# Average pooling rewritten from tile pools to hand-placed buffers, a hardware loop and manual semaphores

A Trainium2 kernel in Tile, reviewed for correctness before it was run.

## The reference

~~~python
import numpy as np
def setup_inputs():
    return {
        "x": np.random.randn(64, 256, 8192).astype(np.float32),
        "kernel_size": 4,
        "stride": 4,
    }
def reference(x: np.ndarray, kernel_size: int, stride: int) -> np.ndarray:
    batch, channels, length = x.shape
    out_len = (length - kernel_size) // stride + 1
    output = np.zeros((batch, channels, out_len), dtype=np.float32)
    for i in range(out_len):
        start = i * stride
        output[:, :, i] = np.mean(x[:, :, start : start + kernel_size], axis=2)
    return output
import numpy as _np_drawn
_drawn = setup_inputs
def setup_inputs():
    _np_drawn.random.seed(22242034)
    return _drawn()
~~~

## The kernel before

This version passed the check below.

~~~python
from contextlib import ExitStack
import concourse.bass as bass
import concourse.tile as tile
from concourse import mybir
from concourse._compat import with_exitstack
FULL = 16384
PAIR = 2
SINGLE = 8
TAIL = (8192, 4608, 3584)
@with_exitstack
def kernel_body(
    ctx: ExitStack,
    tc: tile.TileContext,
    x: bass.AP,
    kernel_size: bass.AP,
    stride: bass.AP,
    out: bass.AP,
):
    nc = tc.nc
    K, S = int(kernel_size), int(stride)
    assert K == S == 4
    B, C, L = x.shape
    assert L % K == 0
    P = nc.NUM_PARTITIONS
    dt = x.dtype
    add, mult = mybir.AluOpType.add, mybir.AluOpType.mult
    xf = x.rearrange("b c l -> (b c l)")
    of = out.rearrange("b c l -> (b c l)")
    blocks = B * C * L // P // FULL
    assert blocks * P * FULL == B * C * L and sum(TAIL) == FULL and blocks % PAIR == 0
    M = FULL // K
    pin = ctx.enter_context(tc.tile_pool(name="xin", bufs=2))
    pout = ctx.enter_context(tc.tile_pool(name="res", bufs=2))
    def load(xt, a, w):
        src = xf[P * a : P * (a + w)].rearrange("(p m) -> p m", p=P)
        nc.sync.dma_start(out=xt, in_=src)
    def store(engine, o, a, n, m):
        dst = of[P * a : P * (a + n * m)].rearrange("(b p m) -> p b m", b=n, p=P)
        engine.dma_start(out=dst, in_=o.rearrange("p (b m) -> p b m", b=n))
    def sums(xt, o):
        w = xt.shape[1]
        nc.vector.tensor_tensor(out=xt[:, : w // 2], in0=xt[:, ::2], in1=xt[:, 1::2], op=add)
        nc.vector.tensor_tensor(
            out=o, in0=xt[:, : w // 2 : 2], in1=xt[:, 1 : w // 2 : 2], op=add
        )
    xs = {}
    end = blocks - 2
    xe = xf[P * end * FULL :].rearrange("(p m) -> p m", p=P)
    oe = of[P * end * M :].rearrange("(p m) -> p m", p=P)
    edges = [FULL + sum(TAIL[:i]) for i in range(len(TAIL) + 1)]
    pieces = list(zip(edges[:-1], edges[1:]))
    def fetch(i):
        xt = xs[i] = pin.tile([P, FULL], dt, name="xt")
        if i < end:
            load(xt[:, :], i * FULL, FULL)
        elif i == end:
            nc.sync.dma_start(out=xt[:, :], in_=xe[:, :FULL])
        else:
            for a, b in pieces:
                nc.sync.dma_start(out=xt[:, a - FULL : b - FULL], in_=xe[:, a:b])
    fetch(0)
    fetch(1)
    for i in range(blocks - 1):
        k = i % PAIR
        if k == 0:
            ot = pout.tile([P, PAIR * M], dt, name="ot")
        sums(xs.pop(i)[:, :], ot[:, k * M : (k + 1) * M])
        if i + 2 < blocks:
            fetch(i + 2)
        if i == end:
            nc.scalar.mul(ot[:, :M], ot[:, :M], 1.0 / K)
        elif k == PAIR - 1 or i < SINGLE:
            n = 1 if i < SINGLE else PAIR
            o = ot[:, (k + 1 - n) * M : (k + 1) * M]
            nc.scalar.mul(o, o, 1.0 / K)
            store(nc.scalar, o, (i + 1 - n) * M, n, M)
    xt = xs.pop(blocks - 1)
    for a, b in pieces:
        o = ot[:, a // K : b // K]
        sums(xt[:, a - FULL : b - FULL], o)
        if b == 2 * FULL:
            nc.vector.tensor_scalar(out=o, in0=o, scalar1=1.0 / K, scalar2=None, op0=mult)
        else:
            nc.scalar.mul(o, o, 1.0 / K)
        if a == FULL:
            nc.sync.dma_start(out=oe[:, : b // K], in_=ot[:, : b // K])
        else:
            nc.scalar.dma_start(out=oe[:, a // K : b // K], in_=o)
_INS = ['x', 'kernel_size', 'stride']
_OUTS = [((64, 256, 2048), 'float32')]
_NUMBERS = {'kernel_size': 4, 'stride': 4}
def kernel(**inputs):
    import numpy as _np
    import concourse.bacc as _bacc
    import concourse.tile as _tile
    from concourse import mybir as _mybir
    from concourse.bass_utils import run_bass_kernel_spmd as _run
    nc = _bacc.Bacc("TRN2", target_bir_lowering=False, num_devices=1)
    arrays, args = {}, []
    for name in _INS:
        if name in _NUMBERS:
            args.append(_NUMBERS[name])
            continue
        a = _np.ascontiguousarray(inputs[name])
        if a.dtype.kind in "iu":
            a = a.astype(_np.int64)
        arrays[f"in_{name}_dram"] = a
        args.append(nc.dram_tensor(f"in_{name}_dram", a.shape, _mybir.dt.from_np(a.dtype), kind="ExternalInput").ap())
    for i, (shape, dtype) in enumerate(_OUTS):
        dt = _mybir.dt.from_np(_np.dtype(dtype))
        args.append(nc.dram_tensor(f"out_{i}_dram", shape, dt, kind="ExternalOutput").ap())
    with _tile.TileContext(nc) as tc:
        kernel_body(tc, *args)
    r = _run(nc, [arrays], core_ids=[0])
    got = tuple(r.results[0][f"out_{i}_dram"] for i in range(len(_OUTS)))
    return got[0]
~~~

## The change

The kernel computes mean pooling with window and stride 4 by streaming 64 blocks of [128, 16384] through two input buffers and two paired result buffers. The rewrite leaves automatic scheduling and places loads on SP, pair sums on DVE, and scaling and stores on Activation. A 15-trip `nc.Fori` covers blocks 0 to 59, with consuming waits (`wait_ge(...).then_inc(sem, -n)`) so the same immediates serve on every trip. The last four blocks are unrolled, and the final block is cut into three pieces to shorten the tail.

~~~diff
--- before.py
+++ after.py
@@ -4,9 +4,9 @@
 from concourse import mybir
 from concourse._compat import with_exitstack
 FULL = 16384
 PAIR = 2
-SINGLE = 8
+ROUND = 2 * PAIR
 TAIL = (8192, 4608, 3584)
 @with_exitstack
 def kernel_body(
     ctx: ExitStack,
@@ -23,70 +23,96 @@
     assert L % K == 0
     P = nc.NUM_PARTITIONS
     dt = x.dtype
     add, mult = mybir.AluOpType.add, mybir.AluOpType.mult
-    xf = x.rearrange("b c l -> (b c l)")
-    of = out.rearrange("b c l -> (b c l)")
+    tc.close()
+    tc.compile()
+    M = FULL // K
     blocks = B * C * L // P // FULL
-    assert blocks * P * FULL == B * C * L and sum(TAIL) == FULL and blocks % PAIR == 0
-    M = FULL // K
-    pin = ctx.enter_context(tc.tile_pool(name="xin", bufs=2))
-    pout = ctx.enter_context(tc.tile_pool(name="res", bufs=2))
-    def load(xt, a, w):
-        src = xf[P * a : P * (a + w)].rearrange("(p m) -> p m", p=P)
-        nc.sync.dma_start(out=xt, in_=src)
-    def store(engine, o, a, n, m):
-        dst = of[P * a : P * (a + n * m)].rearrange("(b p m) -> p b m", b=n, p=P)
-        engine.dma_start(out=dst, in_=o.rearrange("p (b m) -> p b m", b=n))
-    def sums(xt, o):
-        w = xt.shape[1]
-        nc.vector.tensor_tensor(out=xt[:, : w // 2], in0=xt[:, ::2], in1=xt[:, 1::2], op=add)
-        nc.vector.tensor_tensor(
-            out=o, in0=xt[:, : w // 2 : 2], in1=xt[:, 1 : w // 2 : 2], op=add
+    loop = blocks - ROUND
+    assert blocks * P * FULL == B * C * L and blocks % ROUND == 0 and sum(TAIL) == FULL
+    xb = x.rearrange("b c l -> (b c l)").rearrange("(n p m) -> n p m", p=P, m=FULL)
+    ob = out.rearrange("b c l -> (b c l)").rearrange("(n p m) -> p n m", p=P, m=M)
+    xt0 = ctx.enter_context(nc.sbuf_tensor([P, FULL], dt))
+    xt1 = ctx.enter_context(nc.sbuf_tensor([P, FULL], dt))
+    ot0 = ctx.enter_context(nc.sbuf_tensor([P, PAIR * M], dt))
+    ot1 = ctx.enter_context(nc.sbuf_tensor([P, PAIR * M], dt))
+    xt, ot = [xt0, xt1], [ot0, ot1]
+    full = [nc.alloc_semaphore(f"full{k}") for k in range(2)]
+    piece = [nc.alloc_semaphore(f"piece{k}") for k in range(len(TAIL))]
+    free = nc.alloc_semaphore("free")
+    sums_done = nc.alloc_semaphore("sums_done")
+    scaled = nc.alloc_semaphore("scaled")
+    scaled_last = nc.alloc_semaphore("scaled_last")
+    stored = [nc.alloc_semaphore(f"stored{k}") for k in range(2)]
+    def take(engine, sem, n):
+        engine.wait_ge(sem, n).then_inc(sem, -n)
+    def load(i, k):
+        nc.sync.dma_start(out=xt[k][:, :], in_=xb[i]).then_inc(full[k], 16)
+    def sums(t, o, loaded, result_free=None):
+        w = t.shape[1]
+        pairs = nc.vector.tensor_tensor(out=t[:, : w // 2], in0=t[:, ::2], in1=t[:, 1::2], op=add)
+        pairs.wait_op(loaded, 16, "sem-ge").then_inc(loaded, -16)
+        nc.vector.drain()
+        if result_free is not None:
+            take(nc.vector, result_free, 16)
+        return nc.vector.tensor_tensor(
+            out=o, in0=t[:, : w // 2 : 2], in1=t[:, 1 : w // 2 : 2], op=add
         )
-    xs = {}
-    end = blocks - 2
-    xe = xf[P * end * FULL :].rearrange("(p m) -> p m", p=P)
-    oe = of[P * end * M :].rearrange("(p m) -> p m", p=P)
-    edges = [FULL + sum(TAIL[:i]) for i in range(len(TAIL) + 1)]
+    def scale(o, done):
+        take(nc.scalar, sums_done, 1)
+        nc.scalar.mul(o, o, 1.0 / K).then_inc(done, 1)
+    def pair(i, q, ahead):
+        for k in range(PAIR):
+            o = ot[q][:, k * M : (k + 1) * M]
+            sums(xt[k][:, :], o, full[k], stored[q] if k == 0 else None).then_inc(free, 1)
+            take(nc.sync, free, 1)
+            ahead(k)
+        nc.vector.drain().then_inc(sums_done, 1)
+        scale(ot[q][:, :], scaled)
+        take(nc.scalar, scaled, 1)
+        o = ot[q][:, :].rearrange("p (n m) -> p n m", n=PAIR)
+        nc.scalar.dma_start(out=ob[:, bass.ds(i, PAIR), :], in_=o).then_inc(stored[q], 16)
+    for k in range(2):
+        load(k, k)
+        nc.scalar.sem_inc(stored[k], 16)
+    edges = [sum(TAIL[:i]) for i in range(len(TAIL) + 1)]
     pieces = list(zip(edges[:-1], edges[1:]))
-    def fetch(i):
-        xt = xs[i] = pin.tile([P, FULL], dt, name="xt")
-        if i < end:
-            load(xt[:, :], i * FULL, FULL)
-        elif i == end:
-            nc.sync.dma_start(out=xt[:, :], in_=xe[:, :FULL])
+    xe, oe = xb[blocks - 1], ob[:, blocks - 1, :]
+    def ahead_of_last(k):
+        if k == 0:
+            load(blocks - 2, 0)
         else:
-            for a, b in pieces:
-                nc.sync.dma_start(out=xt[:, a - FULL : b - FULL], in_=xe[:, a:b])
-    fetch(0)
-    fetch(1)
-    for i in range(blocks - 1):
-        k = i % PAIR
-        if k == 0:
-            ot = pout.tile([P, PAIR * M], dt, name="ot")
-        sums(xs.pop(i)[:, :], ot[:, k * M : (k + 1) * M])
-        if i + 2 < blocks:
-            fetch(i + 2)
-        if i == end:
-            nc.scalar.mul(ot[:, :M], ot[:, :M], 1.0 / K)
-        elif k == PAIR - 1 or i < SINGLE:
-            n = 1 if i < SINGLE else PAIR
-            o = ot[:, (k + 1 - n) * M : (k + 1) * M]
-            nc.scalar.mul(o, o, 1.0 / K)
-            store(nc.scalar, o, (i + 1 - n) * M, n, M)
-    xt = xs.pop(blocks - 1)
-    for a, b in pieces:
-        o = ot[:, a // K : b // K]
-        sums(xt[:, a - FULL : b - FULL], o)
-        if b == 2 * FULL:
-            nc.vector.tensor_scalar(out=o, in0=o, scalar1=1.0 / K, scalar2=None, op0=mult)
+            for sem, (a, b) in zip(piece, pieces):
+                nc.sync.dma_start(out=xt[1][:, a:b], in_=xe[:, a:b]).then_inc(sem, 16)
+    engines = (mybir.EngineType.SP, mybir.EngineType.DVE, mybir.EngineType.Activation)
+    with nc.Fori(0, loop // ROUND, 1, engines=engines) as r:
+        for q in range(2):
+            i = r * ROUND + q * PAIR
+            pair(i, q, lambda k: load(i + (PAIR + k), k))
+    pair(loop, 0, ahead_of_last)
+    o = ot[1][:, :M]
+    sums(xt[0][:, :], o, full[0], stored[1])
+    nc.vector.drain().then_inc(sums_done, 1)
+    scale(o, scaled_last)
+    take(nc.sync, scaled_last, 1)
+    nc.sync.dma_start(out=ob[:, blocks - 2, :], in_=o).then_inc(stored[1], 16)
+    for sem, (a, b) in zip(piece, pieces):
+        o = ot[1][:, M + a // K : M + b // K]
+        sums(xt[1][:, a:b], o, sem)
+        if b == FULL:
+            nc.vector.drain()
+            means = nc.vector.tensor_scalar(
+                out=o, in0=o, scalar1=1.0 / K, scalar2=None, op0=mult
+            )
+            means.then_inc(scaled, 1)
         else:
-            nc.scalar.mul(o, o, 1.0 / K)
-        if a == FULL:
-            nc.sync.dma_start(out=oe[:, : b // K], in_=ot[:, : b // K])
-        else:
-            nc.scalar.dma_start(out=oe[:, a // K : b // K], in_=o)
+            nc.vector.drain().then_inc(sums_done, 1)
+            scale(o, scaled)
+        take(nc.scalar, scaled, 1)
+        nc.scalar.dma_start(out=oe[:, a // K : b // K], in_=o).then_inc(stored[1], 16)
+    take(nc.sync, stored[0], 16)
+    take(nc.sync, stored[1], 16 * (1 + len(TAIL)))
 _INS = ['x', 'kernel_size', 'stride']
 _OUTS = [((64, 256, 2048), 'float32')]
 _NUMBERS = {'kernel_size': 4, 'stride': 4}
 def kernel(**inputs):
~~~

## The check

The check is the build for the chip, then a run in the instruction-level simulator with its race detector on. The run must end, and the outputs must be finite and agree with the reference within bounds. The ways it can end:

A. it passes
B. a data race: two accesses to the same memory (SBUF, PSUM or DRAM) that nothing orders, a PSUM bank conflict among them
C. a semaphore race: a wait that different increments can meet, or an increment or clear that is not ordered with a wait and can change what the wait sees
D. deadlock or hang: instructions wait on each other for ever, whether the build finds the cycle, the simulator stops, or the run times out
E. NaN or inf turns up in an output or on the way
F. wrong values: finite, but they differ from the reference by more than the check allows
G. a read of memory that was never written or still holds another tile's data, or an access out of bounds
H. the build refuses the kernel: no space, an operand or instruction that the hardware rules do not allow, or a check of the builder such as low-precision accumulation
I. the chip stops the program with an error

## The review, before the run

**Space and indices.** Two inputs at 64 KiB and two results at 32 KiB make 192 KiB per partition. That is under the roughly 208 KiB the Trainium skill leaves usable ("SBUF — State Buffer"). `blocks` is 64 and `loop` is 60, so r runs 0 to 14. The last trip handles blocks 56 to 59 and prefetches 60 and 61. `pair(loop, 0, ahead_of_last)` then fetches 62 and the pieces of 63. No block is missed or loaded twice.

**Input buffers and `full[k]`.** The SP load adds 16. `pairs.wait_op(loaded, 16, "sem-ge").then_inc(loaded, -16)` consumes it. The reload waits on `free`, raised by the second add after `nc.vector.drain()`, so both the reads and the decrement precede the next DMA. Safe.

**In-place pair add.** Output j is written after inputs 2j and 2j+1 are read, as in the version that passed. A drain separates it from the dependent second add. Safe.

**`free` and `sums_done`.** DVE may run ahead and leave a count of 2. Each has one producer, its increments are in order across drains, and each has one consumer. A wait for 1 therefore always includes the oldest increment. Safe.

**`stored[q]`.** The 16 from `sem_inc` plus 15 loop stores feed 16 DVE takes on each `stored[q]`. For q=0 the last take is in the pair at block 60, and its store feeds SP's final take. For q=1 the last take is at block 62. The four final stores then add 64, matching `16 * (1 + len(TAIL))`. All four follow DVE's last take through `sums_done`. Safe.

**Result buffers.** DVE overwrites `ot[q]` only after its store has landed. Activation scales after `sums_done`, which is raised on a drain. Tail slices of `ot[1]` are disjoint. Every byte read has been written.

**`scaled_last`.** One Activation increment and one SP take, on its own semaphore. Safe.

**`scaled`: least trust.** In the loop this semaphore is private to Activation: `nc.scalar.mul(o, o, 1.0 / K).then_inc(done, 1)`, then `take(nc.scalar, scaled, 1)`. The wait is what holds the store until the multiply completes. A sequencer instruction waits only for dispatch of earlier work, as the Trainium skill says ("PSUM — Partial Sum Buffer").

In the tail a second producer appears. For the piece with `b == FULL`, DVE does `means.then_inc(scaled, 1)`. What orders that increment after Activation's earlier takes of `scaled`? For piece 2, DVE waits on `piece[2]`, raised by an SP load issued long before. It then runs its adds, a drain and the `tensor_scalar`. None of these waits on Activation's multiply for piece 1 or piece 0, nor on the multiply of the pair at block 60. DVE's last dependence on Activation is `stored[1]` from the pair at block 58.

So `scaled >= 1` for piece 1 can be met by its own multiply or by DVE's increment for piece 2. In the second case the store of piece 1 is issued while `mul` is still writing that slice. The final take would then consume the multiply's increment. The totals balance, so nothing hangs.

With likely timings the bad order does not occur. Piece 1's multiply covers 1152 elements, a little over 1 µs. DVE needs 1792 + 896 cycles of adds, about 2.8 µs, before the final scale. Values should come out right, but a detector working from ordering rather than observed time should object. A separate semaphore for `means`, as `scaled_last` already is for block 62, would remove the ambiguity.

**Other risks.** `tc.close()`, `tc.compile()`, negative increments and dynamic `xb[i]` depend on the builder accepting them. The numerics match the old kernel.

Chances: A 0.26, B 0.05, C 0.55, D 0.03, E 0.01, F 0.02, G 0.02, H 0.05, I 0.01.

Forecast: C

## The result

The version failed with a semaphore race.

~~~text
SemaphoreRace: DVE (I-225) increments semaphore 107:scaled from 0 to 1 and is not ordered after Activation (I-194)'s wait for it >= 1, which can be met by Activation (I-193) (incremented it to 1) and also by this update: on hardware the wait may pass after either.
~~~

## The repair

A later version passed the same check. Against the failing version:

~~~diff
--- before.py
+++ after.py
@@ -40,7 +40,6 @@
     full = [nc.alloc_semaphore(f"full{k}") for k in range(2)]
     piece = [nc.alloc_semaphore(f"piece{k}") for k in range(len(TAIL))]
     free = nc.alloc_semaphore("free")
-    sums_done = nc.alloc_semaphore("sums_done")
     scaled = nc.alloc_semaphore("scaled")
     scaled_last = nc.alloc_semaphore("scaled_last")
     stored = [nc.alloc_semaphore(f"stored{k}") for k in range(2)]
@@ -48,30 +47,35 @@
         engine.wait_ge(sem, n).then_inc(sem, -n)
     def load(i, k):
         nc.sync.dma_start(out=xt[k][:, :], in_=xb[i]).then_inc(full[k], 16)
-    def sums(t, o, loaded, result_free=None):
-        w = t.shape[1]
-        pairs = nc.vector.tensor_tensor(out=t[:, : w // 2], in0=t[:, ::2], in1=t[:, 1::2], op=add)
-        pairs.wait_op(loaded, 16, "sem-ge").then_inc(loaded, -16)
+    def scale(o, done):
         nc.vector.drain()
-        if result_free is not None:
-            take(nc.vector, result_free, 16)
-        return nc.vector.tensor_tensor(
-            out=o, in0=t[:, : w // 2 : 2], in1=t[:, 1 : w // 2 : 2], op=add
-        )
-    def scale(o, done):
-        take(nc.scalar, sums_done, 1)
-        nc.scalar.mul(o, o, 1.0 / K).then_inc(done, 1)
+        means = nc.vector.tensor_scalar(out=o, in0=o, scalar1=1.0 / K, scalar2=None, op0=mult)
+        means.then_inc(done, 1)
     def pair(i, q, ahead):
         for k in range(PAIR):
-            o = ot[q][:, k * M : (k + 1) * M]
-            sums(xt[k][:, :], o, full[k], stored[q] if k == 0 else None).then_inc(free, 1)
+            take(nc.vector, full[k], 16)
+            if k == 0:
+                take(nc.vector, stored[q], 16)
+            nc.vector.tensor_reduce(
+                out=ot[q][:, k * M : (k + 1) * M],
+                in_=xt[k][:, :].rearrange("p (m k) -> p m k", k=K),
+                op=add,
+                axis=mybir.AxisListType.X,
+            ).then_inc(free, 1)
             take(nc.sync, free, 1)
             ahead(k)
-        nc.vector.drain().then_inc(sums_done, 1)
         scale(ot[q][:, :], scaled)
         take(nc.scalar, scaled, 1)
         o = ot[q][:, :].rearrange("p (n m) -> p n m", n=PAIR)
         nc.scalar.dma_start(out=ob[:, bass.ds(i, PAIR), :], in_=o).then_inc(stored[q], 16)
+    def sums(t, o, loaded):
+        w = t.shape[1]
+        take(nc.vector, loaded, 16)
+        nc.vector.tensor_tensor(out=t[:, : w // 2], in0=t[:, ::2], in1=t[:, 1::2], op=add)
+        nc.vector.drain()
+        nc.vector.tensor_tensor(
+            out=o, in0=t[:, : w // 2 : 2], in1=t[:, 1 : w // 2 : 2], op=add
+        )
     for k in range(2):
         load(k, k)
         nc.scalar.sem_inc(stored[k], 16)
@@ -90,24 +94,16 @@
             i = r * ROUND + q * PAIR
             pair(i, q, lambda k: load(i + (PAIR + k), k))
     pair(loop, 0, ahead_of_last)
+    take(nc.vector, stored[1], 16)
     o = ot[1][:, :M]
-    sums(xt[0][:, :], o, full[0], stored[1])
-    nc.vector.drain().then_inc(sums_done, 1)
+    sums(xt[0][:, :], o, full[0])
     scale(o, scaled_last)
     take(nc.sync, scaled_last, 1)
     nc.sync.dma_start(out=ob[:, blocks - 2, :], in_=o).then_inc(stored[1], 16)
     for sem, (a, b) in zip(piece, pieces):
         o = ot[1][:, M + a // K : M + b // K]
         sums(xt[1][:, a:b], o, sem)
-        if b == FULL:
-            nc.vector.drain()
-            means = nc.vector.tensor_scalar(
-                out=o, in0=o, scalar1=1.0 / K, scalar2=None, op0=mult
-            )
-            means.then_inc(scaled, 1)
-        else:
-            nc.vector.drain().then_inc(sums_done, 1)
-            scale(o, scaled)
+        scale(o, scaled)
         take(nc.scalar, scaled, 1)
         nc.scalar.dma_start(out=oe[:, a // K : b // K], in_=o).then_inc(stored[1], 16)
     take(nc.sync, stored[0], 16)
~~~

## Which parts matter

Each of these was run through the same check:

- only the part of the repair at lines 93 to 95 (from `o = ot[1][:, :M]`) of the failing version: failed with a semaphore race, as before
- only the part of the repair at lines 102 to 110 (from `if b == FULL:`) of the failing version: deadlocked ("DeadlockException: Deadlock detected! / simulate(): machine quiescent with 2 timeline(s) still parked — deadlock: /   core 0 I-208: parked on SemWait { wait: SyncWait { sync_type: semaphore, id: 106, ant_name: Some("sums_done"), wait_mode: sem_ge_imm, wait_value: Some(1), wait_reg: None }, receive_overhead_ns: 4 }")
- the repair without its part at lines 43 to 43 (from `sums_done = nc.alloc_semaphore("sums_done")`) of the failing version: passed the check

## Why

The fault is that `scaled` gets a second producer in the tail. Everywhere else Activation raises it, through `nc.scalar.mul(o, o, 1.0 / K).then_inc(done, 1)`, and Activation consumes it, through `take(nc.scalar, scaled, 1)`. For the piece with `b == FULL`, DVE raises it instead with `means.then_inc(scaled, 1)`, and nothing makes DVE wait for Activation's takes in the pair at block 60 or in the first two pieces.

The tool's numbers can be placed by counting back in code order from I-225, the `tensor_scalar` of the last piece.
- That piece has five instructions, I-221 to I-225.
- The two pieces before it have eight each, I-205 to I-220.
- Block 62 has nine, I-196 to I-204.

The last three instructions of `pair(loop, 0, ahead_of_last)` are then the multiply I-193, the take I-194 and the store I-195. The deadlocked run supports the count. With only the tail part applied, the take of `sums_done` for the first piece falls on I-208, the number that run printed.

So the wait named is the one that holds the store of blocks 60 and 61 until their multiply ends. After raising `sums_done` for that pair, DVE waits only on these:
- `full[0]`, raised by an SP load.
- `stored[1]`, whose 16 comes from the store of the pair at block 58, issued before I-193.
- The three `piece` semaphores, raised by SP loads.

None of these depends on I-194 having passed. By ordering alone, I-225 may raise `scaled` from 0 to 1 before I-193 does, so either can meet I-194. The takes for the first two pieces have the same weakness, but the tool's message names this one.

The repair rewrites `scale` so that DVE does every scaling: `means.then_inc(done, 1)`. The tail loop calls `scale(o, scaled)` for all pieces. Now only DVE raises `scaled`, in its own order, and only Activation takes it. The first wait cannot pass before the first increment, and each later wait needs the next one. This cures the fault; the ordering is real, not hidden from the check. `sums_done` no longer has a purpose.

The runs of parts settle the following.
- Moving `take(nc.vector, stored[1], 16)` ahead of the block 62 sums and dropping that block's `nc.vector.drain().then_inc(sums_done, 1)` still failed with a semaphore race, so that part does not cure it.
- Deleting `sums_done` is tidying: the repair passed without the deletion.
- The tail part alone deadlocked. It drops `nc.vector.drain().then_inc(sums_done, 1)` for the pieces, while the old `scale` still begins with `take(nc.scalar, sums_done, 1)`. The waiter is I-208, in the first piece. Earlier increments have been consumed by earlier takes, and no later line in code order raises `sums_done`. This deadlock comes from half a repair and is not the original fault.

The rewritten tail therefore needs the new `scale`. By the code the reverse does not hold: with the new `scale`, both branches of the old tail would raise `scaled` from DVE (not run). The `tensor_reduce` in `pair` and the change from `wait_op` to `take` do not touch who raises `scaled`. No run isolates them.

A smaller repair would give `means` its own semaphore and take that one for the last piece. It would keep Activation's multiplies (not run).

## On a chip

The ordering is missing on a chip too: if DVE's increment came first, Activation could issue a store while its multiply was still writing, and unscaled sums could reach DRAM, since the Trainium skill ("PSUM — Partial Sum Buffer") says a sequencer waits only for dispatch of earlier engine work. By cycle counts from the code it is unlikely: the multiply for blocks 60 and 61 covers 8192 elements, about 7 µs, while DVE has roughly 25 µs of adds before I-225. No chip run is shown.

## The review in hindsight

The forecast was right, and so was the cause. The deciding step was asking "What orders that increment after Activation's earlier takes of `scaled`?" and then looking among DVE's waits for the last link to Activation: "DVE's last dependence on Activation is `stored[1]` from the pair at block 58." It also kept likely timing apart from ordering, which is why correct values did not turn the forecast to A.

One small gap remains. The worked example was piece 1, the nearest wait in time, whereas the tool named the take in the pair at block 60. The review did list "nor on the multiply of the pair at block 60", so the earlier wait was covered, but its timing was not worked out. The suggested separate semaphore differs from the repair made, which moved every scaling to DVE, and was not run.

## What to carry to other kernels

When a semaphore is consumed by wait-and-decrement, list every engine that raises it, the tail and special cases included. With a second producer, look for a chain of waits to the new increment from each earlier consuming wait, or from the increment meant to meet that wait; balanced totals and favourable timing do not replace that chain. When moving work from one engine to another, move the increment and its matching wait together: in the run of the tail part alone, a wait kept without its increment deadlocked.
